# A change to a kernel

A Trainium2 kernel in Tile for eight cores. Each change is traced through the code before it is run; then its result is given, and at the end why.

## The inputs

From the reference program:

~~~python
D_MODEL = 1024
BATCH = 1
SEQ = 1024
DEPTH = 1
GRID_W = 64
WIN_R = 8
WIN_C = 16
NA_HEADS = 8
NA_HEAD_DIM = D_MODEL // 16
NA_WIDTH = NA_HEADS * NA_HEAD_DIM
GLA_HEADS = 4
GLA_DK = D_MODEL // 16
GLA_DV = D_MODEL // 8
GLA_KEY_WIDTH = GLA_HEADS * GLA_DK
GLA_VAL_WIDTH = GLA_HEADS * GLA_DV
GLA_RANK = 16
GLA_TAU = 16.0
HGRN_HEADS = 4
HGRN_DK = 128
HGRN_DV = D_MODEL // 8
HGRN_KEY_WIDTH = HGRN_HEADS * HGRN_DK
HGRN_VAL_WIDTH = HGRN_HEADS * HGRN_DV
CHUNK = 16
N_BRANCHES = 3
PROJ_SIZES = (NA_WIDTH, NA_WIDTH, NA_WIDTH,
              GLA_KEY_WIDTH, GLA_KEY_WIDTH, GLA_VAL_WIDTH, GLA_VAL_WIDTH, 2 * GLA_RANK,
              HGRN_KEY_WIDTH, 2 * HGRN_KEY_WIDTH, HGRN_VAL_WIDTH, HGRN_VAL_WIDTH,
              N_BRANCHES * D_MODEL)
PROJ_WIDTH = sum(PROJ_SIZES)
FFN_HIDDEN = ((8 * D_MODEL // 3 + 255) // 256) * 256
N_MOD = 6
RMS_EPS = 1e-6
NEG_INF = -1e30
F_FLOOR = 1e-30
kernel_name = 'hybrid_na_gla_hgrn2_encoder'
_drawn_inputs = setup_float32
def setup_float32(seed: int = 0) -> dict:
    key = jax.random.key(0)
    ks = jax.random.split(key, 24)
    nrm = lambda k, shape, scale: jax.random.normal(k, shape, jnp.float32) * scale
    return {
        'x': nrm(ks[0], (BATCH, SEQ, D_MODEL), 1.0),
        'c': nrm(ks[1], (BATCH, D_MODEL), 1.0),
        'w_ada': nrm(ks[2], (DEPTH, D_MODEL, N_MOD * D_MODEL), D_MODEL ** -0.5),
        'b_ada': nrm(ks[3], (DEPTH, N_MOD * D_MODEL), 0.02),
        'norm1_w': 1.0 + nrm(ks[4], (DEPTH, D_MODEL), 0.02),
        'w_in': nrm(ks[5], (DEPTH, D_MODEL, PROJ_WIDTH), D_MODEL ** -0.5),
        'na_rpb': nrm(ks[6], (DEPTH, NA_HEADS, 2 * WIN_R - 1, 2 * WIN_C - 1), 0.1),
        'gla_lr_up': nrm(ks[7], (DEPTH, 2, GLA_RANK, GLA_KEY_WIDTH), GLA_RANK ** -0.5),
        'gla_lr_bias': nrm(ks[8], (DEPTH, 2, GLA_KEY_WIDTH), 0.02),
        'gla_norm_w': 1.0 + nrm(ks[9], (DEPTH, GLA_DV), 0.02),
        'hgrn_lb_logits': nrm(ks[10], (DEPTH, 2 * HGRN_KEY_WIDTH), 1.0),
        'hgrn_norm_w': 1.0 + nrm(ks[11], (DEPTH, HGRN_DV), 0.02),
        'w_proj_na': nrm(ks[12], (DEPTH, NA_WIDTH, D_MODEL), NA_WIDTH ** -0.5),
        'w_proj_gla': nrm(ks[13], (DEPTH, GLA_VAL_WIDTH, D_MODEL), GLA_VAL_WIDTH ** -0.5),
        'w_proj_hgrn': nrm(ks[14], (DEPTH, HGRN_VAL_WIDTH, D_MODEL), HGRN_VAL_WIDTH ** -0.5),
        'w_out': nrm(ks[15], (DEPTH, D_MODEL, D_MODEL), D_MODEL ** -0.5),
        'norm2_w': 1.0 + nrm(ks[16], (DEPTH, D_MODEL), 0.02),
        'w_ffn_gate': nrm(ks[17], (DEPTH, D_MODEL, FFN_HIDDEN), D_MODEL ** -0.5),
        'w_ffn_up': nrm(ks[18], (DEPTH, D_MODEL, FFN_HIDDEN), D_MODEL ** -0.5),
        'w_ffn_down': nrm(ks[19], (DEPTH, FFN_HIDDEN, D_MODEL), FFN_HIDDEN ** -0.5),
        'final_norm_w': 1.0 + nrm(ks[20], (D_MODEL,), 0.02),
    }
def setup_float32(seed=0):
    import zlib
    import numpy as np
    out = dict(_drawn_inputs(seed))
    spreads = {}
    factors = {'norm1_w': 4.489,
     'na_rpb': 79.175,
     'gla_lr_bias': 22.076,
     'gla_norm_w': 25.45,
     'hgrn_norm_w': 26.31,
     'norm2_w': 17.354,
     'final_norm_w': 24.605}
    for name, (base, spread) in spreads.items():
        noise = np.random.default_rng([zlib.crc32(name.encode()), seed]).standard_normal(out[name].shape)
        drawn = base * np.exp(spread * noise) if base else spread * noise
        out[name] = __import__('jax').numpy.asarray(drawn.astype(out[name].dtype))
    for name, factor in factors.items():
        out[name] = (out[name] * factor).astype(out[name].dtype)
    return out
def setup_inputs():
    return {k: jnp.asarray(v).astype(jnp.bfloat16) for k, v in setup_float32(0).items()}
~~~

## The kernel

This version passes the check below. Parts that the changes do not touch are left out, as marked.

~~~python
import numpy as np
import ml_dtypes
import concourse.bass as bass
from concourse import mybir
from concourse.kernels.custom_comms.mesh import (
    tile_mesh_allgather_device,
    tile_mesh_alltoall_device,
)
BF = mybir.dt.bfloat16
F32 = mybir.dt.float32
U8 = mybir.dt.uint8
AF = mybir.ActivationFunctionType
OP = mybir.AluOpType
AX = mybir.AxisListType
CORES = ("core_a", "core_b", "hbm")
ALL = [list(range(8))]
D = 1024
FH = 2816
def input_shard_spec():
    return {
        "na_rpb": (None, CORES, None, None),
    }
def _consts():
# ... lines 24 to 29 left out
        for base, n, d0 in ((0, 896, -3), (896, 640, -2)):
# ... lines 31 to 40 left out
    rev = eye[::-1]
# ... lines 42 to 52 left out
    b = ml_dtypes.bfloat16
    return (
        dm.astype(b),
        np.concatenate([eye, rev, f64], 1).astype(b),
        perm.astype(b),
        lm.reshape(128, 192),
        eye,
    )
def kernel(tc, ins, outs):
    nc = tc.nc
    V, S, G, T, SP = nc.vector, nc.scalar, nc.gpsimd, nc.tensor, nc.sync
# ... lines 64 to 70 left out
    mod_g = nc.dram_tensor("mod_g", [4096], F32)
    rp_d = nc.dram_tensor("rp_d", [640], BF)
    pid = nc.partition_id()
    rev = pid // 4
    h4 = pid % 4
    w_in = ins["w_in"][0]
    wv = w_in.rearrange("(k p) n -> p k n", p=128)
    from contextlib import ExitStack
    es = ExitStack()
    with es:
        cst = es.enter_context(tc.sbuf_pool(name="cst", bufs=1))
        pp = es.enter_context(tc.psum_pool(name="pp", bufs=1))
        def bank(dt=F32, n=512):
            return pp.tile([128, n], dt, tag="a", bufs=4, name="ps_a")
        def bank2():
            return pp.tile([128, 640], F32, tag="s2", bufs=2, name="ps_s2")
        NB = 14
        wpool = es.enter_context(tc.sbuf_pool(name="wst", bufs=NB))
        cnt = {"alloc": 0, "rel": 0}
        def slot_tile():
            assert cnt["alloc"] - NB < cnt["rel"], "slot still in use"
            cnt["alloc"] += 1
            return wpool.tile([128, 4096], BF, tag="w", name="w")
        half = cst.tile([128, 16], F32, name="half")
        G.memset(half[:], -0.5)
        dmy = cst.tile([128, 1], F32, name="dmy")
        G.memset(dmy[:], 1.0)
        early = es.enter_context(ExitStack())
        ep = early.enter_context(tc.sbuf_pool(name="early", bufs=1))
        wa = slot_tile()[:, 0:2048].rearrange("p (k n) -> p k n", k=8)
        xr = [slot_tile()[:].rearrange("p (t n) -> p t n", t=4) for _ in range(2)]
        xT = [slot_tile()[:].rearrange("p (k n) -> p k n", k=8) for _ in range(2)]
        wfA = slot_tile()[:].rearrange("p (k n) -> p k n", k=8)
        wfB = slot_tile()[:, 0 : 8 * 336].rearrange("p (k n) -> p k n", k=8)
        wa2 = slot_tile()[:].rearrange("p (k n) -> p k n", k=8)
        wav = ins["w_ada"][0].rearrange("(k p) n -> p k n", p=128)
        man = tc.manual_schedule()
        man.__enter__()
        c8 = ep.tile([8, 128], BF, name="c8")
        SP.dma_start(out=c8[:], in_=ins["c"][0].rearrange("(k p) -> k p", p=128))
        for i in range(2):
            (S if i else SP).dma_start(
                out=wa[:, 4 * i : 4 * i + 4, :], in_=wav[:, 4 * i : 4 * i + 4, bass.ds(pid * 256, 256)]
            )
        idj = cst.tile([128, 384], BF, name="idj")
        G.dma_start(out=idj[:], in_=ij_d[:, :])
        I, J, F64 = idj[:, 0:128], idj[:, 128:256], idj[:, 256:384]
        ba = ep.tile([1, 256], BF, name="ba")
        G.dma_start(out=ba[:], in_=ins["b_ada"][:, bass.ds(pid * 256, 256)])
        eye8 = cst.tile([8, 8], F32, name="eye8")
        G.dma_start(out=eye8[:], in_=eye_d[0:8, 0:8])
        pm = cst.tile([128, 128], BF, name="pm")
        G.dma_start(out=pm[:], in_=perm_d[bass.ds(rev, 1), :, :].rearrange("o p n -> p (o n)"))
        nst = cst.tile([16, 128], BF, name="nst")
        G.dma_start(out=nst[0:8, :], in_=ins["norm1_w"][0].rearrange("(k p) -> k p", p=128))
        G.dma_start(out=nst[8:16, :], in_=ins["norm2_w"][0].rearrange("(k p) -> k p", p=128))
        rp = ep.tile([1, 2, 640], BF, name="rp")
        V.memset(rp[:], 0.0)
        G.dma_start(out=rp[:, 0, 64:529], in_=ins["na_rpb"][0].rearrange("o a b -> o (a b)"))
        lmk = cst.tile([128, 192], U8, name="lmk")
        G.dma_start(out=lmk[:], in_=lm_d[:, :])
        lru = cst.tile([16, 64], BF, name="lru")
# ... lines 133 to 138 left out
        lrb16 = cst.tile([128, 1], BF, name="lrb16")
# ... lines 140 to 147 left out
        G.tensor_tensor(out=dmy[:], in0=dmy[:], in1=half[:, 0:1], op=OP.pow)
        x = ins["x"][0]
        def load_x(t):
            row = rev * (7 - 2 * t) + t
            return SP.dma_start(out=xr[t // 4][:, t % 4, :], in_=x[bass.ds(row * 128, 128), :])
        for t in range(6):
            load_x(t)
        th = ep.tile([8, 128], F32, name="th")
        ca8 = ep.tile([8, 128], BF, name="ca8")
        S.activation(out=th[:], in_=c8[:], func=AF.Sigmoid)
        V.tensor_tensor(out=ca8[:], in0=th[:], in1=c8[:], op=OP.mult)
        psb = bank(BF, 1024)
        T.transpose(out=psb[:, 0:8], in_=ca8[:], identity=idj[0:8, 0:8])
        ca = cst.tile([128, 8], BF, name="ca")
        V.tensor_copy(out=ca[:], in_=psb[:, 0:8])
        ml = ep.tile([1, 256], F32, name="ml")
# ... lines 164 to 166 left out
        cnt["rel"] = 1
        gate = V.tensor_tensor(out=ml[:], in0=ps0[0:1, 0:256], in1=ba[:], op=OP.add)
        mrow = ep.tile([8, 256], F32, name="mrow")
        tile_mesh_allgather_device(tc, mrow[:], ml[:], "R p f -> S (R p) f", replica_groups=ALL)
        def after(inst, dep):
            tc.add_manual_dep(
                inst.ins, dep.ins.name,
                mybir.DependencyInfo(mybir.DependencyClass.Sync, mybir.DependencyReason.DATA),
                reason="bulk loads stay behind the modulation exchange",
            )
        after(load_x(6), gate)
        load_x(7)
        segs = [
            (wfA, 0, 3616 + pid * 128, 128),
            (wfA, 128, 3104 + h4 * 128, 128),
            (wfB, 320, 3072 + rev * 16, 16),
            (wfB, 192, 4640 + h4 * 128, 128),
            (wfB, 64, 2048 + h4 * 128, 128),
            (wfB, 0, 1024 + pid * 64, 64),
            (wfA, 256, 1536 + h4 * 64, 64),
            (wfA, 320, 1792 + h4 * 64, 64),
            (wfA, 384, pid * 64, 64),
            (wfA, 448, 512 + pid * 64, 64),
        ]
        xo = cst.tile([128, D], BF, name="xo")
        for i, (tl, dst, src, n) in enumerate(segs):
            SP.dma_start(out=tl[:, :, dst : dst + n], in_=wv[:, :, bass.ds(src, n)])
            if i == 5:
                SP.dma_start(out=xo[:], in_=x[bass.ds(pid * 128, 128), :])
        ssq = ep.tile([128, 16], F32, name="ssq")
        rst = ep.tile([128, 16], F32, name="rst")
        def rstd(dst, src, n, eps=1e-6):
            G.tensor_scalar(out=src, in0=src, scalar1=1.0 / n, scalar2=eps, op0=OP.mult, op1=OP.add)
            G.tensor_tensor(out=dst, in0=src, in1=half[:, 0 : src.shape[1]], op=OP.pow)
        junk = ep.tile([128, D], BF, name="junk")
        junk2 = ep.tile([128, D], BF, name="junk2")
        def sumsq(eng, src, col):
            if eng is S:
                S.activation(out=junk[:], in_=src, func=AF.Square, accum_out=ssq[:, col : col + 1])
            else:
                V.scalar_tensor_tensor(
                    out=junk2[:], in0=src, scalar=1.0, in1=src, op0=OP.mult, op1=OP.mult,
                    accum_out=ssq[:, col : col + 1],
                )
        xoT = ep.tile([128, 8, 128], BF, name="xoT")
        def trans(src, col, dst, pmat):
            dg = ep.tile([128, 128], BF, name="dg", bufs=4)
            V.tensor_scalar_mul(out=dg[:], in0=pmat, scalar1=rst[:, col : col + 1])
            for g in range(2):
                ps = bank()
                for kk in range(4):
                    k = g * 4 + kk
                    T.matmul(
                        ps[:, kk * 128 : kk * 128 + 128],
                        lhsT=src[:, k * 128 : k * 128 + 128], rhs=dg[:], start=True, stop=True,
                    )
                o = dst(g)
                i = ps[:].rearrange("p (k n) -> p k n", k=4)
                if g == 0 or col % 2:
                    S.copy(out=o, in_=i)
                else:
                    V.tensor_copy(out=o, in_=i)
        def xsrc(t):
            return xo[:] if t == 8 else xr[t // 4][:, t % 4, :]
        def stats(*grp):
            for t in grp:
                sumsq(S if t % 2 else V, xsrc(t), t)
            rstd(rst[:, grp[0] : grp[-1] + 1], ssq[:, grp[0] : grp[-1] + 1], D)
        def xtrans(t):
            trans(xsrc(t), t, lambda g: xT[t // 4][:, g * 4 : g * 4 + 4, (t % 4) * 128 : (t % 4) * 128 + 128], pm[:])
        hT = xT
        def modulate(hf):
            for k in range(8):
                V.tensor_scalar(out=hT[hf][:, k, :], in0=xT[hf][:, k, :], scalar1=A1[:, k : k + 1],
                                scalar2=ab[:, k : k + 1], op0=OP.mult, op1=OP.add)
        stats(0, 1)
        stats(2, 3)
        rfl = rp[:, 0, 64:529]
        rfa = rfl.ap
        V.tensor_copy(
            out=rp[:, 1, 64:529],
            in_=bass.AP(rfl.tensor, rfl.offset + 464, [list(rfa[0]), [-1, 465]]),
        )
        SP.dma_start(out=rp_d[:].rearrange("(o n) -> o n", o=1),
                    in_=rp[:, bass.ds(rev, 1), :].rearrange("p o n -> p (o n)"))
        bia = cst.tile([128, 1536], BF, name="bia")
        braw = cst.tile([128, 896], BF, name="braw")
        msk = cst.tile([128, 1536], BF, name="msk")
        base = rp_d[:]
        for q in range(2):
            SP.dma_start(
                out=braw[q * 64 : q * 64 + 64, :],
                in_=bass.AP(
                    base.tensor,
                    base.offset + (64 + 15 - 63 + (1 - q) * 31),
                    [[1, 64], [31, 14], [1, 64]],
                ),
            )
        SP.dma_start(out=msk[:], in_=dm_d[bass.ds(rev, 1), :, :].rearrange("o p n -> p (o n)"))
        SP.dma_start(out=wa2[:], in_=wav[:, :, bass.ds(2048 + pid * 512, 512)])
        xtrans(0)
        xtrans(1)
        stats(4, 5)
        xtrans(2)
        xtrans(3)
        ab = cst.tile([128, 48], F32, name="ab")
        nwc = cst.tile([128, 16], F32, name="nwc")
        A1 = cst.tile([128, 8], F32, name="A1")
        A2 = cst.tile([128, 8], F32, name="A2")
        psb = bank(BF, 1024)
        T.transpose(out=psb[:, 0:8], in_=nst[0:8, :], identity=idj[0:8, 0:8])
        V.tensor_copy(out=nwc[:, 0:8], in_=psb[:, 0:8])
        ps = bank()
        for j in range(2):
            T.transpose(out=ps[:, j * 8 : j * 8 + 8], in_=mrow[:, j * 128 : j * 128 + 128], identity=eye8[:])
        V.tensor_copy(out=ab[:, 0:16].rearrange("p (r j) -> p j r", j=2),
                      in_=ps[:, 0:16].rearrange("p (j r) -> p j r", j=2))
        V.scalar_tensor_tensor(out=A1[:], in0=ab[:, 8:16], scalar=1.0, in1=nwc[:, 0:8], op0=OP.add, op1=OP.mult)
        modulate(0)
        stats(6, 7)
        xtrans(4)
        xtrans(5)
        xtrans(6)
        xtrans(7)
        modulate(1)
        cnt["rel"] = 3
        stats(8)
        trans(xo[:], 8, lambda g: xoT[:, g * 4 : g * 4 + 4, :], I)
        hoT = cst.tile([128, 8, 128], BF, name="hoT")
        for k in range(8):
            G.tensor_scalar(out=hoT[:, k, :], in0=xoT[:, k, :], scalar1=A1[:, k : k + 1],
                            scalar2=ab[:, k : k + 1], op0=OP.mult, op1=OP.add)
        gv = ins["w_ffn_gate"][0].rearrange("(k p) n -> p k n", p=128)
        uv = ins["w_ffn_up"][0].rearrange("(k p) n -> p k n", p=128)
        dv = ins["w_ffn_down"][0].rearrange("(k p) n -> p k n", p=128)
        wov = ins["w_out"][0].rearrange("(k p) n -> p k n", p=128)
        specs = []
        for c0 in [2560, 5152] + [5664 + 512 * j for j in range(6)]:
            specs.append((wv[:, :, c0 : c0 + 512], 8, 512))
        for n in ("w_proj_na", "w_proj_gla", "w_proj_hgrn"):
            specs.append((ins[n][0].rearrange("(k p) n -> p k n", p=128), 4, D))
        for i in range(2):
            specs.append((wov[:, 4 * i : 4 * i + 4, :], 4, D))
        for j0 in range(0, 22, 4):
            nj = min(4, 22 - j0)
            for vw in (gv, uv):
                specs.append((vw[:, :, j0 * 128 : (j0 + nj) * 128], 8, nj * 128))
        for j0 in range(0, 22, 4):
            nj = min(4, 22 - j0)
            specs.append((dv[:, j0 : j0 + nj, :], nj, D))
        wts = []
        def pump():
            while len(wts) < len(specs) and cnt["alloc"] - NB < cnt["rel"]:
                src, k, n = specs[len(wts)]
                t = slot_tile()[:, 0 : k * n].rearrange("p (k n) -> p k n", k=k)
                SP.dma_start(out=t, in_=src)
                wts.append(t)
        def release(n=1):
            cnt["rel"] += n
            pump()
        pump()
        early.close()
        lin = es.enter_context(ExitStack())
        lp = lin.enter_context(tc.sbuf_pool(name="lin", bufs=1, reuse_waits="tile"))
        W = (1024, 512)
        qr = [lp.tile([128, W[b]], BF, name=f"qr{b}") for b in range(2)]
        qP = [lp.tile([128, W[b]], BF, name=f"qP{b}") for b in range(2)]
        kS = [lp.tile([128, 1024], BF, name=f"kS{b}") for b in range(2)]
        Tl = [{1 << n: lp.tile([128, W[b] >> n], F32, name=f"T{b}_{n}") for n in range(8)} for b in range(2)]
        S32 = [lp.tile([128, 256], BF, name=f"S32{b}") for b in range(2)]
        PT = [lp.tile([128, 8, 128], BF, name=f"PT{b}") for b in range(2)]
        vt = lp.tile([128, 8, 336], BF, name="vt")
# ... lines 339 to 343 left out
        send = cst.tile([128, 8, 320], BF, name="send")
        qz = lp.tile([128, D], BF, name="qz")
        kq = lp.tile([128, D], BF, name="kq")
        G.memset(qz[0:64, :], 0.0)
        nwb = cst.tile([128, 256], BF, name="nwb")
        G.dma_start(out=nwb[:, 0:128], in_=ins["gla_norm_w"][0:1, :].partition_broadcast(128))
        G.dma_start(out=nwb[:, 128:256], in_=ins["hgrn_norm_w"][0:1, :].partition_broadcast(128))
        lrb = cst.tile([128, 1], F32, name="lrb")
        nwh = cst.tile([128, 256], F32, name="nwh")
        def proj(c0, hf):
            ps = bank()
            for k in range(8):
                T.matmul(ps[:], lhsT=wfA[:, k, c0 : c0 + 128], rhs=hT[hf][:, k, :], start=k == 0, stop=k == 7)
            return ps
        ml2 = lp.tile([1, 512], F32, name="ml2")
        ba2 = lp.tile([1, 512], BF, name="ba2")
        G.dma_start(out=ba2[:], in_=ins["b_ada"][:, bass.ds(2048 + pid * 512, 512)])
        mrow2 = lp.tile([8, 512], F32, name="mrow2")
        a = Tl[0][1]
        for hf in range(2):
            sl = slice(hf * 512, hf * 512 + 512)
            ps = proj(0, hf)
            sg = lp.tile([128, 512], F32, tag="sg", name="sg", bufs=2)
            S.activation(out=sg[:], in_=ps[:], func=AF.Sigmoid)
            V.tensor_scalar_max(out=a[:, sl], in0=sg[:], scalar1=1e-30)
            S.activation(out=kS[0][:, sl], in_=ps[:], func=AF.Sigmoid, scale=-1.0)
        for hf in range(2):
            sl = slice(hf * 512, hf * 512 + 512)
            ps = proj(128, hf)
            sg = lp.tile([128, 512], F32, tag="sg", name="sg", bufs=2)
            S.activation(out=sg[:], in_=ps[:], func=AF.Sigmoid)
            V.tensor_tensor(out=qr[0][:, sl], in0=ps[:], in1=sg[:], op=OP.mult)
            V.tensor_tensor(out=qP[0][:, sl], in0=qr[0][:, sl], in1=a[:, sl], op=OP.mult)
        def vproj(c):
            ps = bank()
            for k in range(8):
                T.matmul(ps[:, 0:336], lhsT=hT[c // 4][:, k, (c % 4) * 128 : (c % 4) * 128 + 128],
                         rhs=wfB[:, k, :], start=k == 0, stop=k == 7)
            S.copy(out=vt[:, c, :], in_=ps[:, 0:336])
        def kc(br, c):
            return kS[br][:, c * 128 : c * 128 + 128]
        def qc(src, br, c):
            b0 = c * 128 if br == 0 else (c % 4) * 128
            return src[br][:, b0 : b0 + 128]
        def small(level, src, br):
            ps = bank()
            for c in range(8):
                kk, qq = kc(br, c), qc(src, br, c)
                o = c * 32
                for b in range(4):
                    T.matmul(ps[32 * b : 32 * b + 32, o : o + 32],
                             lhsT=kk[:, 32 * b : 32 * b + 32], rhs=qq[:, 32 * b : 32 * b + 32],
                             start=True, stop=True, tile_position=(0, 32 * b))
            V.copy_predicated(
                out=S32[br][:].rearrange("p (n i) -> p n i", i=32),
# ... lines 399 to 401 left out
        def update(h, br):
            nb = W[br] // (2 * h)
            tl = Tl[br][h]
            tv = tl[:].rearrange("p (n t) -> p n t", t=2)
            qv = qP[br][:].rearrange("p (n t h) -> p n t h", t=2, h=h)[:, :, 1, :]
            V.tensor_tensor(out=qv, in0=qv, in1=tv[:, :, 0:1].to_broadcast([128, nb, h]), op=OP.mult)
            for o in range(1024 // W[br]):
                kv = kS[br][:, o * W[br] : (o + 1) * W[br]].rearrange("p (n t h) -> p n t h", t=2, h=h)[:, :, 0, :]
                V.tensor_tensor(out=kv, in0=kv, in1=tv[:, :, 1:2].to_broadcast([128, nb, h]), op=OP.mult)
            G.tensor_tensor(out=Tl[br][2 * h][:], in0=tv[:, :, 0], in1=tv[:, :, 1], op=OP.mult)
        def lin_levels(br):
            small(0, qr, br)
            yield
            small(1, qP, br)
            yield
            for n in range(4):
                update(1 << n, br)
                small(n + 2, qP, br)
                yield
            update(16, br)
            for b in range(4):
                G.tensor_copy(out=PT[br][32 * b : 32 * b + 32, :, 32 * b : 32 * b + 32],
                              in_=S32[br][32 * b : 32 * b + 32, :].rearrange("p (c i) -> p c i", c=8))
            ps = bank()
            for c in range(8):
                kk, qq = kc(br, c), qc(qP, br, c)
                o = c * 32
                for b in (0, 64):
                    T.matmul(ps[b : b + 32, o : o + 32], lhsT=kk[:, b : b + 32],
                             rhs=qq[:, b + 32 : b + 64], start=True, stop=True, tile_position=(0, b))
            for b in (0, 64):
                S.copy(out=PT[br][b : b + 32, :, b + 32 : b + 64],
                       in_=ps[b : b + 32, 0:256].rearrange("p (c i) -> p c i", c=8))
            yield
            update(32, br)
            ps = bank()
            for c in range(8):
                kk, qq = kc(br, c), qc(qP, br, c)
                T.matmul(ps[0:64, c * 64 : c * 64 + 64], lhsT=kk[:, 0:64], rhs=qq[:, 64:128],
                         start=True, stop=True)
            S.copy(out=PT[br][0:64, :, 64:128], in_=ps[0:64, :].rearrange("p (c i) -> p c i", c=8))
            yield
            update(64, br)
        KT = [lp.tile([128, 8, 128], BF, name=f"KT{b}") for b in range(2)]
        Sb = [lp.tile([128, 8, 128], BF, name=f"Sb{b}") for b in range(2)]
        st = [[lp.tile([128, 128], F32, name=f"st{br}{i}") for i in range(2)] for br in range(2)]
        vs = [slice(192, 320), slice(64, 192)]
        so = [192, 64]
        def lin_out(br):
# ... lines 451 to 455 left out
            for c0, c1 in ((0, 4), (4, 7)):
                ps = bank()
                for c in range(c0, c1):
                    T.matmul(ps[:, (c - c0) * 128 : (c - c0 + 1) * 128], lhsT=KT[br][:, c, :],
                             rhs=vt[:, c, vs[br]], start=True, stop=True)
                for c in range(c0, c1):
                    p = ps[:, (c - c0) * 128 : (c - c0 + 1) * 128]
                    cur, nxt = st[br][c % 2], st[br][(c + 1) % 2]
                    tcol = c if br == 0 else c % 4
                    if c == 0:
                        V.tensor_copy(out=nxt[:], in_=p)
                    else:
                        V.scalar_tensor_tensor(out=nxt[:], in0=cur[:], scalar=Tl[br][128][:, tcol : tcol + 1],
                                               in1=p, op0=OP.mult, op1=OP.add)
                    if br == 1 and c == 3:
                        V.tensor_copy(out=nxt[64:128, :], in_=nxt[0:64, :])
                        V.memset(nxt[0:64, :], 0.0)
                    S.copy(out=Sb[br][:, c + 1, :], in_=nxt[:])
            yield
            for c in range(8):
                ps = bank()
                T.matmul(ps[:, 0:128], lhsT=PT[br][:, c, :], rhs=vt[:, c, vs[br]], start=True, stop=c == 0)
                if c:
                    T.matmul(ps[:, 0:128], lhsT=qc(qP, br, c), rhs=Sb[br][:, c, :], start=False, stop=True)
                slot = rev * (7 - 2 * c) + c
                S.copy(out=send[:, bass.ds(slot, 1), so[br] : so[br] + 128],
                       in_=ps[:, 0:128].unsqueeze(1))
                if c % 4 == 3:
                    yield
        lrT = lp.tile([16, D], BF, name="lrT")
        def gla_qk(hf):
            ps = proj(256, hf)
            o = slice(hf * 64, hf * 64 + 64)
            S.mul(out=qr[1][o, :], in_=ps[0:64, :], mul=0.125)
            V.tensor_copy(out=kS[1][o, hf * 512 : 512 + hf * 512], in_=ps[64:128, :])
        def gla_decay():
            V.tensor_copy(out=lrb[:], in_=lrb16[:])
            psb = bank(BF, 1024)
            for c in range(8):
                T.transpose(out=psb[0:16, c * 128 : c * 128 + 128], in_=vt[:, c, 320:336], identity=I)
            V.tensor_copy(out=lrT[:], in_=psb[0:16, :])
            zp = bank()
            for hf in range(2):
                T.matmul(zp[hf * 64 : hf * 64 + 64, :], lhsT=lru[:],
                         rhs=lrT[:, hf * 512 : hf * 512 + 512], start=True, stop=True)
            za = lp.tile([128, 512], F32, tag="sg", bufs=2, name="za")
            zb = lp.tile([128, 512], F32, tag="sg", bufs=2, name="zb")
            S.activation(out=za[:], in_=zp[:], func=AF.Abs, bias=lrb[:])
            V.tensor_scalar(out=zb[:], in0=zp[:], scalar1=lrb[:], scalar2=0.0, op0=OP.add, op1=OP.min)
            S.activation(out=za[:], in_=za[:], func=AF.Exp, scale=-1.0)
            S.activation(out=za[:], in_=za[:], func=AF.Ln, bias=1.0)
            V.tensor_tensor(out=zb[:], in0=zb[:], in1=za[:], op=OP.subtract)
            S.activation(out=Tl[1][1][:], in_=zb[:], func=AF.Exp, scale=1.0 / 16)
            V.tensor_tensor(out=qP[1][:], in0=qr[1][:], in1=Tl[1][1][:], op=OP.mult)
        def na_qk(hf):
            sl = slice(hf * 512, hf * 512 + 512)
            ps = proj(384, hf)
            S.mul(out=qz[64:128, sl], in_=ps[0:64, :], mul=0.125)
            V.tensor_copy(out=kq[:, sl], in_=ps[:])
        nm = lp.tile([128, 8], F32, name="nm")
        sm = lp.tile([128, 8], F32, name="sm")
        ri = lp.tile([128, 8], F32, name="ri")
        def na_win(t):
            if t < 2:
                return 0, 4, (3 - t) * 128
            if t > 5:
                return 4, 4, (7 - t) * 128
            return t - 2, 5, 896
        naP = {}
        def na_a(t):
# ... lines 526 to 535 left out
            P = lp.tile([128, 640], BF, name="P", bufs=2)
# ... lines 537 to 539 left out
        def na_b(t):
            lo, nk, b0 = na_win(t)
            w = nk * 128
            P = naP[t]
            V.reciprocal(out=ri[:, t : t + 1], in_=sm[:, t : t + 1])
            psb = bank(BF, 1024)
            for j in range(nk):
                T.transpose(out=psb[:, j * 128 : j * 128 + 128], in_=P[:, j * 128 : j * 128 + 128], identity=I)
            Pt = lp.tile([128, 640], BF, name="Pt", bufs=2)
            V.tensor_copy(out=Pt[:, 0:w], in_=psb[:, 0:w])
            naP[t] = Pt
        def na_c(t):
            lo, nk, b0 = na_win(t)
            Pt = naP[t]
            po = bank()
            for j in range(nk):
                T.matmul(po[:, 0:64], lhsT=Pt[:, j * 128 : j * 128 + 128], rhs=vt[:, lo + j, 0:64],
                         start=j == 0, stop=j == nk - 1)
            slot = rev * (7 - 2 * t) + t
            S.mul(out=send[:, bass.ds(slot, 1), 0:64], in_=po[:, 0:64].unsqueeze(1), mul=ri[:, t : t + 1])
        Gt = cst.tile([128, D], BF, name="Gt")
        gt = cst.tile([128, 3072], BF, name="gt")
        def gates(i):
            w = wts[i]
            ps = bank()
            for k in range(8):
                T.matmul(ps[:], lhsT=hoT[:, k, :], rhs=w[:, k, :], start=k == 0, stop=k == 7)
            release()
            if i < 2:
                t1 = cst.tile([128, 512], F32, name="t1")
                S.activation(out=t1[:], in_=ps[:], func=AF.Tanh, scale=0.5)
                V.scalar_tensor_tensor(out=t1[:], in0=t1[:], scalar=1.0, in1=ps[:], op0=OP.add, op1=OP.mult)
                G.tensor_tensor(
                    out=Gt[:, i * 512 : i * 512 + 512].rearrange("p (h n) -> p h n", h=4),
                    in0=t1[:].rearrange("p (h n) -> p h n", h=4),
                    in1=nwh[:, i * 128 : i * 128 + 128].unsqueeze(1).to_broadcast([128, 4, 128]),
                    op=OP.mult,
                )
            else:
                S.activation(out=gt[:, (i - 2) * 512 : (i - 1) * 512], in_=ps[:], func=AF.Tanh, scale=0.5)
        H = lin_levels(0)
        for c in range(8):
            vproj(c)
            next(H)
        gla_qk(0)
        gla_qk(1)
        next(H, None)
        ps0 = bank()
        for k in range(8):
            T.matmul(ps0[0:1, :], lhsT=ca[:, k : k + 1], rhs=wa2[:, k, :], start=k == 0, stop=k == 7)
        V.tensor_tensor(out=ml2[:], in0=ps0[0:1, :], in1=ba2[:], op=OP.add)
        tile_mesh_allgather_device(tc, mrow2[:], ml2[:], "R p f -> S (R p) f", replica_groups=ALL)
        gla_decay()
        V.tensor_tensor(out=bia[:, 0:896], in0=braw[:], in1=msk[:, 0:896], op=OP.min)
        V.tensor_tensor(out=bia[:, 896:1536], in0=braw[:, 128:768], in1=msk[:, 896:1536], op=OP.min)
        V.tensor_scalar_mul(out=nwh[:], in0=nwb[:], scalar1=0.5)
        na_qk(0)
        na_qk(1)
        release(5)
        HO = lin_out(0)
        GL = lin_levels(1)
        next(HO)
        next(GL)
        next(HO)
        next(GL)
        na_a(0)
        next(HO)
        next(GL)
        na_a(1)
        na_b(0)
        next(HO)
        next(GL)
        na_c(0)
        t = 1
        for _ in range(4):
            na_a(t + 1)
            na_b(t)
            next(GL)
            na_c(t)
            t += 1
        next(GL, None)
        psb = bank(BF, 1024)
        T.transpose(out=psb[:, 0:16], in_=nst[:], identity=idj[0:16, 0:16])
        V.tensor_copy(out=nwc[:, 8:16], in_=psb[:, 8:16])
        ps = bank()
        for j in range(4):
            T.transpose(out=ps[:, j * 8 : j * 8 + 8], in_=mrow2[:, j * 128 : j * 128 + 128], identity=eye8[:])
        V.tensor_copy(out=ab[:, 16:48].rearrange("p (r j) -> p j r", j=4),
                      in_=ps[:, 0:32].rearrange("p (j r) -> p j r", j=4))
        V.scalar_tensor_tensor(out=A2[:], in0=ab[:, 32:40], scalar=1.0, in1=nwc[:, 8:16], op0=OP.add, op1=OP.mult)
        G.dma_start(out=mod_g[:].rearrange("(r f) -> r f", r=8), in_=mrow2[:])
        GO = lin_out(1)
        for i in range(4):
            if t < 7:
                na_a(t + 1)
            na_b(t)
            next(GO, None)
            if t >= 6:
                gates(t - 6)
            na_c(t)
            t += 1
            if t > 7:
                break
        for _ in GO:
            pass
        lin.close()
        wk = es.enter_context(tc.sbuf_pool(name="wk", bufs=1, reuse_waits="tile"))
        recv = wk.tile([128, 8, 320], BF, name="recv")
        tile_mesh_alltoall_device(tc, recv[:], send[:], replica_groups=ALL)
        g1b = wk.tile([128, D], F32, name="g1b")
        G.dma_start(out=g1b[:], in_=mod_g[0:1024].rearrange("(o n) -> o n", o=1).partition_broadcast(128))
        g2b = wk.tile([128, D], F32, name="g2b")
        G.dma_start(out=g2b[:], in_=mod_g[3072:4096].rearrange("(o n) -> o n", o=1).partition_broadcast(128))
        fnw = wk.tile([128, D], BF, name="fnw")
# ... lines 654 to 660 left out
        yT = wk.tile([128, 3, 4, 128], BF, name="yT")
        rna = wk.tile([128, 8, 64], BF, name="rna")
        V.tensor_copy(out=rna[:], in_=recv[:, :, 0:64])
        pscs = []
        for br, o in ((0, 64), (1, 192)):
            ps = bank()
            T.matmul(ps[:], lhsT=I, rhs=recv[:, 0:4, o : o + 128], start=True, stop=False)
            T.matmul(ps[:], lhsT=J, rhs=recv[:, 4:8, o : o + 128], start=False, stop=True)
            pscs.append(ps)
        psn = bank()
        for f in range(4):
            T.matmul(psn[:, f * 128 : f * 128 + 128], lhsT=rna[:, 2 * f : 2 * f + 2, :].rearrange("p a b -> p (a b)"),
                     rhs=I if f < 2 else J, start=True, stop=True)
        ss = wk.tile([128, 8], F32, name="ss")
        rs = wk.tile([128, 8], F32, name="rs")
        y = wk.tile([128, D], BF, name="y")
        for br in range(2):
            sq = wk.tile([128, 512], F32, name="sq", bufs=2)
            S.activation(out=sq[:], in_=pscs[br][:], func=AF.Square)
            V.tensor_reduce(out=ss[:, br * 4 : br * 4 + 4], in_=sq[:].rearrange("p (h n) -> p h n", h=4),
                            axis=AX.X, op=OP.add)
            rstd(rs[:, br * 4 : br * 4 + 4], ss[:, br * 4 : br * 4 + 4], 128)
        S.copy(out=yT[:, 0, :, :], in_=psn[:].rearrange("p (k n) -> p k n", k=4))
        mb = {}
        def wproj(b, n):
            sl = slice(n * 512, n * 512 + 512)
            ps = bank()
            for k in range(4):
                T.matmul(ps[:], lhsT=yT[:, b, k, :], rhs=wp[b][:, k, sl], start=k == 0, stop=k == 3)
            m = wk.tile([128, 512], BF, name=f"m{b}{n}")
            V.scalar_tensor_tensor(out=m[:], in0=gt[:, b * 1024 + n * 512 : b * 1024 + n * 512 + 512],
                                   scalar=1.0, in1=ps[:], op0=OP.add, op1=OP.mult)
            mb[b, n] = m
# ... lines 694 to 710 left out
        mT = wk.tile([128, 8, 128], BF, name="mT")
# ... lines 712 to 718 left out
        x1 = wk.tile([128, D], F32, name="x1")
        s2 = wk.tile([128, 8], F32, name="s2")
        jk = wk.tile([128, D], BF, name="jk")
        def resid(ps, n, gb, dst, prev, sc):
            sl = slice(n * 512, n * 512 + 512)
            V.tensor_tensor(out=dst[:, sl], in0=ps, in1=gb[:, sl], op=OP.mult)
            V.tensor_tensor(out=dst[:, sl], in0=dst[:, sl], in1=prev[:, sl], op=OP.add)
            S.activation(out=jk[:, sl], in_=dst[:, sl], func=AF.Square, accum_out=s2[:, sc + n : sc + n + 1])
# ... lines 727 to 733 left out
        V.tensor_tensor(out=s2[:, 2:3], in0=s2[:, 0:1], in1=s2[:, 1:2], op=OP.add)
        rstd(s2[:, 3:4], s2[:, 2:3], D)
        hn = wk.tile([128, D], BF, name="hn")
        V.tensor_scalar_mul(out=hn[:], in0=x1[:], scalar1=s2[:, 3:4])
        psb = bank(BF, 1024)
        for k in range(8):
            T.transpose(out=psb[:, k * 128 : k * 128 + 128], in_=hn[:, k * 128 : k * 128 + 128], identity=I)
        h2 = wk.tile([128, 8, 128], BF, name="h2")
# ... lines 742 to 748 left out
        fT = wk.tile([128, 22, 128], BF, name="fT")
        wi = 13
        for j0 in range(0, 22, 4):
# ... lines 752 to 763 left out
            sgl = wk.tile([128, 512], BF, name="sgl", bufs=2)
# ... lines 765 to 778 left out
        x2 = wk.tile([128, D], F32, name="x2")
        for n in range(2):
            resid(pd[n][:], n, g2b, x2, x1, 4)
        V.tensor_tensor(out=s2[:, 6:7], in0=s2[:, 4:5], in1=s2[:, 5:6], op=OP.add)
        rstd(s2[:, 7:8], s2[:, 6:7], D)
        of = wk.tile([128, D], BF, name="of")
        V.scalar_tensor_tensor(out=of[:], in0=x2[:], scalar=s2[:, 7:8], in1=fnw[:], op0=OP.mult, op1=OP.mult)
# ... lines 786 to 795 left out
~~~

## The check

Each version is built for the chip and then run in the instruction-level simulator with its race detector on. The run must end, and the outputs must be finite and agree with the reference within bounds. A version can fail by a data race, a semaphore race, a deadlock, NaN or inf, wrong values, a read of memory that it has not written, or a refusal by the build. The simulator fills memory that was never written with NaN and refuses most reads of bytes that still belong to an earlier tile. Tile gives a tile its slot at its first write; tiles of one tag take their slots in the order in which the code first writes them, while other ready work may be reordered; a deadlock over slots is found when the kernel is built.

## Change 1, to the kernel above

~~~diff
--- before.py
+++ after.py
@@ -84,7 +84,7 @@
             return pp.tile([128, n], dt, tag="a", bufs=4, name="ps_a")
         def bank2():
             return pp.tile([128, 640], F32, tag="s2", bufs=2, name="ps_s2")
-        NB = 14
+        NB = 13
         wpool = es.enter_context(tc.sbuf_pool(name="wst", bufs=NB))
         cnt = {"alloc": 0, "rel": 0}
         def slot_tile():
@@ -96,7 +96,7 @@
         dmy = cst.tile([128, 1], F32, name="dmy")
         G.memset(dmy[:], 1.0)
         early = es.enter_context(ExitStack())
-        ep = early.enter_context(tc.sbuf_pool(name="early", bufs=1))
+        ep = early.enter_context(tc.sbuf_pool(name="early", bufs=1, side="right"))
         wa = slot_tile()[:, 0:2048].rearrange("p (k n) -> p k n", k=8)
         xr = [slot_tile()[:].rearrange("p (t n) -> p t n", t=4) for _ in range(2)]
         xT = [slot_tile()[:].rearrange("p (k n) -> p k n", k=8) for _ in range(2)]
@@ -199,16 +199,121 @@
             G.tensor_scalar(out=src, in0=src, scalar1=1.0 / n, scalar2=eps, op0=OP.mult, op1=OP.add)
             G.tensor_tensor(out=dst, in0=src, in1=half[:, 0 : src.shape[1]], op=OP.pow)
         junk = ep.tile([128, D], BF, name="junk")
-        junk2 = ep.tile([128, D], BF, name="junk2")
+        xoT = ep.tile([128, 8, 128], BF, name="xoT")
+        junk2 = xoT[:].rearrange("p k n -> p (k n)")
         def sumsq(eng, src, col):
             if eng is S:
                 S.activation(out=junk[:], in_=src, func=AF.Square, accum_out=ssq[:, col : col + 1])
             else:
                 V.scalar_tensor_tensor(
-                    out=junk2[:], in0=src, scalar=1.0, in1=src, op0=OP.mult, op1=OP.mult,
+                    out=junk2, in0=src, scalar=1.0, in1=src, op0=OP.mult, op1=OP.mult,
                     accum_out=ssq[:, col : col + 1],
                 )
         xoT = ep.tile([128, 8, 128], BF, name="xoT")
+        def dgm(col, pmat):
+            dg = ep.tile([128, 128], BF, name="dg", bufs=4)
+            V.tensor_scalar_mul(out=dg[:], in0=pmat, scalar1=rst[:, col : col + 1])
+            return dg
+        def tmm(src, dg):
+            pss = []
+            for g in range(2):
+                ps = bank() if g else bank2()
+                for kk in range(4):
+                    k = g * 4 + kk
+                    T.matmul(
+                        ps[:, kk * 128 : kk * 128 + 128],
+                        lhsT=src[:, k * 128 : k * 128 + 128], rhs=dg[:], start=True, stop=True,
+                    )
+                pss.append(ps)
+            return pss
+        def evac(pss, col, dst):
+            for g in range(2):
+                i = pss[g][:, 0:512].rearrange("p (k n) -> p k n", k=4)
+                if g == 0 or col % 4 == 3:
+                    S.copy(out=dst(g), in_=i)
+                else:
+                    V.tensor_copy(out=dst(g), in_=i)
+        def xsrc(t):
+            return xo[:] if t == 8 else xr[t // 4][:, t % 4, :]
+        def stats(*grp):
+            for t in grp:
+                sumsq(S if t % 2 else V, xsrc(t), t)
+            rstd(rst[:, grp[0] : grp[-1] + 1], ssq[:, grp[0] : grp[-1] + 1], D)
+        def xdst(t):
+            return lambda g: xT[t // 4][:, g * 4 : g * 4 + 4, (t % 4) * 128 : (t % 4) * 128 + 128]
+        hT = xT
+        def modulate(hf):
+            for k in range(8):
+                if k % 8 in (3, 6, 7):
+                    S.activation(out=hT[hf][:, k, :], in_=xT[hf][:, k, :], func=AF.Identity,
+                                 scale=A1[:, k : k + 1], bias=ab[:, k : k + 1])
+                else:
+                    V.tensor_scalar(out=hT[hf][:, k, :], in0=xT[hf][:, k, :], scalar1=A1[:, k : k + 1],
+                                    scalar2=ab[:, k : k + 1], op0=OP.mult, op1=OP.add)
+        stats(0, 1)
+        stats(2, 3)
+        rfl = rp[:, 0, 64:529]
+        rfa = rfl.ap
+        d0, d1 = dgm(0, pm[:]), dgm(1, pm[:])
+        p0, p1 = tmm(xsrc(0), d0), tmm(xsrc(1), d1)
+        d2, d3 = dgm(2, pm[:]), dgm(3, pm[:])
+        evac(p0, 0, xdst(0))
+        evac(p1, 1, xdst(1))
+        p2, p3 = tmm(xsrc(2), d2), tmm(xsrc(3), d3)
+        stats(4, 5)
+        evac(p2, 2, xdst(2))
+        evac(p3, 3, xdst(3))
+        ab = cst.tile([128, 48], F32, name="ab")
+        nwc = cst.tile([128, 16], F32, name="nwc")
+        A1 = cst.tile([128, 8], F32, name="A1")
+        A2 = cst.tile([128, 8], F32, name="A2")
+        psb = bank(BF, 1024)
+        T.transpose(out=psb[:, 0:16], in_=nst[:], identity=idj[0:16, 0:16])
+        V.tensor_copy(out=nwc[:], in_=psb[:, 0:16])
+        ps = bank()
+        for j in range(2):
+            T.transpose(out=ps[:, j * 8 : j * 8 + 8], in_=mrow[:, j * 128 : j * 128 + 128], identity=eye8[:])
+        V.tensor_copy(out=ab[:, 0:16].rearrange("p (r j) -> p j r", j=2),
+                      in_=ps[:, 0:16].rearrange("p (j r) -> p j r", j=2))
+        V.scalar_tensor_tensor(out=A1[:], in0=ab[:, 8:16], scalar=1.0, in1=nwc[:, 0:8], op0=OP.add, op1=OP.mult)
+        modulate(0)
+        V.tensor_copy(
+            out=rp[:, 1, 64:529],
+            in_=bass.AP(rfl.tensor, rfl.offset + 464, [list(rfa[0]), [-1, 465]]),
+        )
+        segs = [
+            (wfA, 0, 3616 + pid * 128, 128),
+            (wfA, 128, 3104 + h4 * 128, 128),
+            (wfB, 320, 3072 + rev * 16, 16),
+            (wfB, 192, 4640 + h4 * 128, 128),
+            (wfB, 64, 2048 + h4 * 128, 128),
+            (wfB, 0, 1024 + pid * 64, 64),
+            (wfA, 256, 1536 + h4 * 64, 64),
+            (wfA, 320, 1792 + h4 * 64, 64),
+            (wfA, 384, pid * 64, 64),
+            (wfA, 448, 512 + pid * 64, 64),
+        ]
+        xo = cst.tile([128, D], BF, name="xo")
+        for i, (tl, dst, src, n) in enumerate(segs):
+            SP.dma_start(out=tl[:, :, dst : dst + n], in_=wv[:, :, bass.ds(src, n)])
+            if i == 5:
+                SP.dma_start(out=xo[:], in_=x[bass.ds(pid * 128, 128), :])
+        ssq = ep.tile([128, 16], F32, name="ssq")
+        rst = ep.tile([128, 16], F32, name="rst")
+        def rstd(dst, src, n, eps=1e-6):
+            G.tensor_scalar(out=src, in0=src, scalar1=1.0 / n, scalar2=eps, op0=OP.mult, op1=OP.add)
+            G.tensor_tensor(out=dst, in0=src, in1=half[:, 0 : src.shape[1]], op=OP.pow)
+        junk = ep.tile([128, D], BF, name="junk")
+        xoT = ep.tile([128, 8, 128], BF, name="xoT")
+        junk2 = xoT[:].rearrange("p k n -> p (k n)")
+        def sumsq(eng, src, col):
+            if eng is S:
+                S.activation(out=junk[:], in_=src, func=AF.Square, accum_out=ssq[:, col : col + 1])
+            else:
+                V.scalar_tensor_tensor(
+                    out=junk2, in0=src, scalar=1.0, in1=src, op0=OP.mult, op1=OP.mult,
+                    accum_out=ssq[:, col : col + 1],
+                )
         def trans(src, col, dst, pmat):
             dg = ep.tile([128, 128], BF, name="dg", bufs=4)
             V.tensor_scalar_mul(out=dg[:], in0=pmat, scalar1=rst[:, col : col + 1])
@@ -264,38 +369,26 @@
             )
         SP.dma_start(out=msk[:], in_=dm_d[bass.ds(rev, 1), :, :].rearrange("o p n -> p (o n)"))
         SP.dma_start(out=wa2[:], in_=wav[:, :, bass.ds(2048 + pid * 512, 512)])
-        xtrans(0)
-        xtrans(1)
-        stats(4, 5)
-        xtrans(2)
-        xtrans(3)
-        ab = cst.tile([128, 48], F32, name="ab")
-        nwc = cst.tile([128, 16], F32, name="nwc")
-        A1 = cst.tile([128, 8], F32, name="A1")
-        A2 = cst.tile([128, 8], F32, name="A2")
-        psb = bank(BF, 1024)
-        T.transpose(out=psb[:, 0:8], in_=nst[0:8, :], identity=idj[0:8, 0:8])
-        V.tensor_copy(out=nwc[:, 0:8], in_=psb[:, 0:8])
-        ps = bank()
-        for j in range(2):
-            T.transpose(out=ps[:, j * 8 : j * 8 + 8], in_=mrow[:, j * 128 : j * 128 + 128], identity=eye8[:])
-        V.tensor_copy(out=ab[:, 0:16].rearrange("p (r j) -> p j r", j=2),
-                      in_=ps[:, 0:16].rearrange("p (j r) -> p j r", j=2))
-        V.scalar_tensor_tensor(out=A1[:], in0=ab[:, 8:16], scalar=1.0, in1=nwc[:, 0:8], op0=OP.add, op1=OP.mult)
-        modulate(0)
-        stats(6, 7)
-        xtrans(4)
-        xtrans(5)
-        xtrans(6)
-        xtrans(7)
-        modulate(1)
-        cnt["rel"] = 3
-        stats(8)
-        trans(xo[:], 8, lambda g: xoT[:, g * 4 : g * 4 + 4, :], I)
+        def half1():
+            d4, d5 = dgm(4, pm[:]), dgm(5, pm[:])
+            stats(6, 7)
+            p4, p5 = tmm(xsrc(4), d4), tmm(xsrc(5), d5)
+            evac(p4, 4, xdst(4))
+            evac(p5, 5, xdst(5))
+            d6, d7 = dgm(6, pm[:]), dgm(7, pm[:])
+            p6, p7 = tmm(xsrc(6), d6), tmm(xsrc(7), d7)
+            evac(p6, 6, xdst(6))
+            evac(p7, 7, xdst(7))
+            modulate(1)
+            cnt["rel"] = 3
         hoT = cst.tile([128, 8, 128], BF, name="hoT")
-        for k in range(8):
-            G.tensor_scalar(out=hoT[:, k, :], in0=xoT[:, k, :], scalar1=A1[:, k : k + 1],
-                            scalar2=ab[:, k : k + 1], op0=OP.mult, op1=OP.add)
+        def own():
+            stats(8)
+            d8 = dgm(8, I)
+            evac(tmm(xo[:], d8), 8, lambda g: xoT[:, g * 4 : g * 4 + 4, :])
+            for k in range(8):
+                G.tensor_scalar(out=hoT[:, k, :], in0=xoT[:, k, :], scalar1=A1[:, k : k + 1],
+                                scalar2=ab[:, k : k + 1], op0=OP.mult, op1=OP.add)
         gv = ins["w_ffn_gate"][0].rearrange("(k p) n -> p k n", p=128)
         uv = ins["w_ffn_up"][0].rearrange("(k p) n -> p k n", p=128)
         dv = ins["w_ffn_down"][0].rearrange("(k p) n -> p k n", p=128)
@@ -324,8 +417,6 @@
         def release(n=1):
             cnt["rel"] += n
             pump()
-        pump()
-        early.close()
         lin = es.enter_context(ExitStack())
         lp = lin.enter_context(tc.sbuf_pool(name="lin", bufs=1, reuse_waits="tile"))
         W = (1024, 512)
@@ -360,15 +451,13 @@
         G.dma_start(out=ba2[:], in_=ins["b_ada"][:, bass.ds(2048 + pid * 512, 512)])
         mrow2 = lp.tile([8, 512], F32, name="mrow2")
         a = Tl[0][1]
-        for hf in range(2):
+        def hgrn_proj(hf):
             sl = slice(hf * 512, hf * 512 + 512)
             ps = proj(0, hf)
             sg = lp.tile([128, 512], F32, tag="sg", name="sg", bufs=2)
             S.activation(out=sg[:], in_=ps[:], func=AF.Sigmoid)
             V.tensor_scalar_max(out=a[:, sl], in0=sg[:], scalar1=1e-30)
             S.activation(out=kS[0][:, sl], in_=ps[:], func=AF.Sigmoid, scale=-1.0)
-        for hf in range(2):
-            sl = slice(hf * 512, hf * 512 + 512)
             ps = proj(128, hf)
             sg = lp.tile([128, 512], F32, tag="sg", name="sg", bufs=2)
             S.activation(out=sg[:], in_=ps[:], func=AF.Sigmoid)
@@ -489,7 +578,6 @@
             S.mul(out=qr[1][o, :], in_=ps[0:64, :], mul=0.125)
             V.tensor_copy(out=kS[1][o, hf * 512 : 512 + hf * 512], in_=ps[64:128, :])
         def gla_decay():
-            V.tensor_copy(out=lrb[:], in_=lrb16[:])
             psb = bank(BF, 1024)
             for c in range(8):
                 T.transpose(out=psb[0:16, c * 128 : c * 128 + 128], in_=vt[:, c, 320:336], identity=I)
@@ -577,10 +665,23 @@
                 )
             else:
                 S.activation(out=gt[:, (i - 2) * 512 : (i - 1) * 512], in_=ps[:], func=AF.Tanh, scale=0.5)
+        hgrn_proj(0)
+        half1()
+        pump()
+        vproj(0)
+        vproj(1)
+        hgrn_proj(1)
         H = lin_levels(0)
-        for c in range(8):
+        next(H)
+        next(H)
+        for c in range(2, 8):
             vproj(c)
             next(H)
+        own()
+        V.tensor_copy(out=lrb[:], in_=lrb16[:])
+        V.tensor_tensor(out=bia[:, 0:896], in0=braw[:], in1=msk[:, 0:896], op=OP.min)
+        V.tensor_tensor(out=bia[:, 896:1536], in0=braw[:, 128:768], in1=msk[:, 896:1536], op=OP.min)
+        V.tensor_scalar_mul(out=nwh[:], in0=nwb[:], scalar1=0.5)
         gla_qk(0)
         gla_qk(1)
         next(H, None)
@@ -590,9 +691,6 @@
         V.tensor_tensor(out=ml2[:], in0=ps0[0:1, :], in1=ba2[:], op=OP.add)
         tile_mesh_allgather_device(tc, mrow2[:], ml2[:], "R p f -> S (R p) f", replica_groups=ALL)
         gla_decay()
-        V.tensor_tensor(out=bia[:, 0:896], in0=braw[:], in1=msk[:, 0:896], op=OP.min)
-        V.tensor_tensor(out=bia[:, 896:1536], in0=braw[:, 128:768], in1=msk[:, 896:1536], op=OP.min)
-        V.tensor_scalar_mul(out=nwh[:], in0=nwb[:], scalar1=0.5)
         na_qk(0)
         na_qk(1)
         release(5)
@@ -643,6 +741,7 @@
         for _ in GO:
             pass
         lin.close()
+        early.close()
         wk = es.enter_context(tc.sbuf_pool(name="wk", bufs=1, reuse_waits="tile"))
         recv = wk.tile([128, 8, 320], BF, name="recv")
         tile_mesh_alltoall_device(tc, recv[:], send[:], replica_groups=ALL)
~~~

### Trace

1. Hunks, in order.
   - `NB` goes 14 to 13 (tag "w").
   - Pool "early" moves to `side="right"`.
   - `junk2` becomes a view of a new `xoT` tile; the old `xoT = ep.tile(...)` context line stays below it.
   - A long block is added: `dgm`, `tmm`, `evac`, `xsrc`, `stats`, `xdst`, `modulate`, calls for row tiles 0 to 5, the modulation transposes, `modulate(0)`, and then a second copy of `segs`, `xo`, the weight DMAs, `ssq`, `rst`, `rstd`, `junk`, `xoT`, `junk2`, `sumsq`.
   - The old `xtrans` calls go, replaced by `half1()` and `own()`; `pump()` and `early.close()` move.
   - The two HGRN projection loops merge into `hgrn_proj(hf)`.
   - `lrb`, `bia`, `nwh` writes move earlier, and the call order changes.
   - `early.close()` lands after `lin.close()`.

2. Weight slots. Eight `slot_tile()` calls come first: wa, xr0, xr1, xT0, xT1, wfA, wfB, wa2. `half1()` sets `cnt["rel"] = 3`, so `pump()` allocates while alloc - 13 < 3, up to 16, giving 8 specs. Tiles 14 to 16 need three freed slots: wa (last read by the modulation matmul), xr0 (last read by the repeated `stats(2, 3)`) and xr1 (last read by `tmm(xsrc(7), d7)` inside `half1`), all before `pump()`. `release(5)` then covers xT0, xT1, wfA, wfB, wa2, whose last readers `vproj(7)`, `na_qk(0)`, `na_qk(1)` and the `wa2` matmul are issued earlier. `gates(0)` needs only `wts[0]`, already loaded. No slot cycle appears.

3. PSUM. `tmm` takes one `bank2()` and one `bank()`. Tag "s2" has 2 buffers of 2560 B, two banks each; tag "a" has 4 banks: 8 in all. p0 and p1 hold both s2 slots; `evac(p0...)` and `evac(p1...)` come before `p2, p3 = tmm(...)`. In `half1`, p4 and p5 are evacuated before p6 and p7. Each matmul writes columns 0 to 511 of its tile, one 2 KiB bank. The "dg" tag has 4 buffers: d0 to d3 are live, and d4 reuses d0 after the matmuls of p0. This closes.

4. Operands. `modulate` in the added block uses `S.activation(... func=AF.Identity, scale=A1[...], bias=ab[...])`. The Trainium skill's ScalarE page allows scale and bias as per-partition pointers and lists identity among the cheap filler functions. `A1`, `ab` and `nwc` are written just above `modulate(0)`. The `nst` transpose is 16 rows with `idj[0:16, 0:16]`, into bf16 PSUM from bf16, and both halves of `nst` come from DMAs issued early. Legal.

5. The repeated block: which names are rebound? `segs`, `xo`, `ssq`, `rst`, `rstd`, `junk`, `xoT`, `junk2`, `sumsq`. The unchanged text that follows then redefines `xsrc`, `stats`, `modulate` (the old all-Vector form) and runs `stats(0, 1)` and `stats(2, 3)` again. Helpers `dgm`, `tmm`, `evac`, `xdst` come from the added block, but as nested functions they look up `rst` and so on when called.

6. Does the second `xo` hang? Tag "xo" has one buffer. The first `xo` is written by a DMA and never read; the second's DMA follows that write. Later `own()` reads the second. The weight DMAs rewrite `wfA` and `wfB` with identical values, ordered as write after write. Three `xoT` tiles: the first is junk for the early stats, the second is never written so takes no slot, the third serves the later stats and then `own()`. Order of first writes is consistent, so no deadlock.

7. Is half 0 damaged by the repeat? `xtrans(0..3)` is gone and `modulate(0)` runs once. The second `stats(0, 1)` and `stats(2, 3)` only read `xr`. Harmless.

8. Now `rst`, by column. First `rst` tile: `stats(0, 1)` writes 0:2, `stats(2, 3)` writes 2:4, and `stats(4, 5)` writes 4:6; `dgm(0..3)` read it. Then `rst = ep.tile([128, 16], F32, name="rst")` runs again: a new tile of the same one-buffer tag. Into it, `stats(0, 1)` writes 0:2 and `stats(2, 3)` writes 2:4. The old line `stats(4, 5)` between the `xtrans` calls is deleted, and no other copy stands after the rebinding.

9. `half1()` opens with `d4, d5 = dgm(4, pm[:]), dgm(5, pm[:])`, and `dgm` reads `scalar1=rst[:, col : col + 1]`. At that call `rst` is the second tile, so columns 4 and 5 are read. Writers of that tile by then: columns 0:4 only. `stats(6, 7)` comes one line later and writes 6:8. Nothing writes 4:6 at any point. Could the old values stand in? With one buffer, the second tile takes the slot the first had, so bytes 16 to 23 of each partition still carry the first tile's rstd. Those bytes belong to the earlier tile, and a read of them is refused; in a fresh place they would be NaN fill. Either way the access is to unwritten memory of that tile.

10. Column 8 by contrast: `own()` runs `stats(8)` before `dgm(8, I)`, so that read is covered.

11. Other moves. `hgrn_proj(0)` and `vproj(0)`, `vproj(1)` need only `hT[0]`, modulated already. `hgrn_proj(1)` follows `half1()`, and `H` starts after it, so `small(0, qr, br)` sees both halves. `bia` reads `braw` and `msk`, loaded earlier; `nwh` reads `nwb`, filled by DMAs. Each is ordered by tile dependencies.

12. Space. One fewer weight slot frees 8192 B. "early" now lives beside "lin": c8 256, ba 512, rp 2560, th 512, ca8 256, ml 1024, mrow 1024, ssq 64, rst 64, junk 2048, xoT 2048, dg 1024, about 11.4 KB. Net growth is about 3.2 KB. Some lin lines are left out, so the total cannot be formed; a refusal for space stays possible but unproven. The repeated tiles add none, since they share tags.

13. Weighing. The read of `rst` columns 4 and 5 in `half1()` happens on every schedule, since no writer exists in the program text. Races, deadlock and operand legality found nothing; space is a residual doubt. The expected first failure is the read of bytes that the second `rst` tile never wrote.

Verdict before the run: it reads memory that it has not written, or goes out of bounds (chance of passing: 4 in 100).

### Result

The version read memory that it had not written, or went out of bounds.

~~~text
concourse.bass_interp.WorkerFailure: Worker process crashed during simulation: 1 (exit code 1), 2 (exit code 1), 3 (exit code 1), 4 (exit code 1), 5 (exit code 1), 6 (exit code 1), 7 (exit code 1), 8 (exit code 1)
Worker 1 raised RuntimeError: Attempt to read data for sbuf tensor rst_307 (id: 46) accessed memory that's potentially conflicting with
- rst_201 (line 197, id: 33)
(The other workers' errors are in this exception's `raised`, and on stderr.)
~~~

## Trying a fix

Step 9 found it: `rst_307` is the repeated `rst`, its columns 4 and 5 unwritten, and `rst_201` (line 197) holds the real values. The slip is the whole pasted block, so the repeat, the old helpers after it and the stray second `xoT` go.

~~~diff
--- before.py
+++ after.py
@@ -210,5 +210,4 @@
                     accum_out=ssq[:, col : col + 1],
                 )
-        xoT = ep.tile([128, 8, 128], BF, name="xoT")
         def dgm(col, pmat):
             dg = ep.tile([128, 128], BF, name="dg", bufs=4)
@@ -278,75 +277,4 @@
         V.scalar_tensor_tensor(out=A1[:], in0=ab[:, 8:16], scalar=1.0, in1=nwc[:, 0:8], op0=OP.add, op1=OP.mult)
         modulate(0)
-        V.tensor_copy(
-            out=rp[:, 1, 64:529],
-            in_=bass.AP(rfl.tensor, rfl.offset + 464, [list(rfa[0]), [-1, 465]]),
-        )
-        segs = [
-            (wfA, 0, 3616 + pid * 128, 128),
-            (wfA, 128, 3104 + h4 * 128, 128),
-            (wfB, 320, 3072 + rev * 16, 16),
-            (wfB, 192, 4640 + h4 * 128, 128),
-            (wfB, 64, 2048 + h4 * 128, 128),
-            (wfB, 0, 1024 + pid * 64, 64),
-            (wfA, 256, 1536 + h4 * 64, 64),
-            (wfA, 320, 1792 + h4 * 64, 64),
-            (wfA, 384, pid * 64, 64),
-            (wfA, 448, 512 + pid * 64, 64),
-        ]
-        xo = cst.tile([128, D], BF, name="xo")
-        for i, (tl, dst, src, n) in enumerate(segs):
-            SP.dma_start(out=tl[:, :, dst : dst + n], in_=wv[:, :, bass.ds(src, n)])
-            if i == 5:
-                SP.dma_start(out=xo[:], in_=x[bass.ds(pid * 128, 128), :])
-        ssq = ep.tile([128, 16], F32, name="ssq")
-        rst = ep.tile([128, 16], F32, name="rst")
-        def rstd(dst, src, n, eps=1e-6):
-            G.tensor_scalar(out=src, in0=src, scalar1=1.0 / n, scalar2=eps, op0=OP.mult, op1=OP.add)
-            G.tensor_tensor(out=dst, in0=src, in1=half[:, 0 : src.shape[1]], op=OP.pow)
-        junk = ep.tile([128, D], BF, name="junk")
-        xoT = ep.tile([128, 8, 128], BF, name="xoT")
-        junk2 = xoT[:].rearrange("p k n -> p (k n)")
-        def sumsq(eng, src, col):
-            if eng is S:
-                S.activation(out=junk[:], in_=src, func=AF.Square, accum_out=ssq[:, col : col + 1])
-            else:
-                V.scalar_tensor_tensor(
-                    out=junk2, in0=src, scalar=1.0, in1=src, op0=OP.mult, op1=OP.mult,
-                    accum_out=ssq[:, col : col + 1],
-                )
-        def trans(src, col, dst, pmat):
-            dg = ep.tile([128, 128], BF, name="dg", bufs=4)
-            V.tensor_scalar_mul(out=dg[:], in0=pmat, scalar1=rst[:, col : col + 1])
-            for g in range(2):
-                ps = bank()
-                for kk in range(4):
-                    k = g * 4 + kk
-                    T.matmul(
-                        ps[:, kk * 128 : kk * 128 + 128],
-                        lhsT=src[:, k * 128 : k * 128 + 128], rhs=dg[:], start=True, stop=True,
-                    )
-                o = dst(g)
-                i = ps[:].rearrange("p (k n) -> p k n", k=4)
-                if g == 0 or col % 2:
-                    S.copy(out=o, in_=i)
-                else:
-                    V.tensor_copy(out=o, in_=i)
-        def xsrc(t):
-            return xo[:] if t == 8 else xr[t // 4][:, t % 4, :]
-        def stats(*grp):
-            for t in grp:
-                sumsq(S if t % 2 else V, xsrc(t), t)
-            rstd(rst[:, grp[0] : grp[-1] + 1], ssq[:, grp[0] : grp[-1] + 1], D)
-        def xtrans(t):
-            trans(xsrc(t), t, lambda g: xT[t // 4][:, g * 4 : g * 4 + 4, (t % 4) * 128 : (t % 4) * 128 + 128], pm[:])
-        hT = xT
-        def modulate(hf):
-            for k in range(8):
-                V.tensor_scalar(out=hT[hf][:, k, :], in0=xT[hf][:, k, :], scalar1=A1[:, k : k + 1],
-                                scalar2=ab[:, k : k + 1], op0=OP.mult, op1=OP.add)
-        stats(0, 1)
-        stats(2, 3)
-        rfl = rp[:, 0, 64:529]
-        rfa = rfl.ap
         V.tensor_copy(
             out=rp[:, 1, 64:529],
~~~

With one `rst` tile, `stats(4, 5)` fills the columns that `half1()` reads, and 6:8 and 8 are written before their readers. Every removed tile shared a tag, so no space is added to a version that already built. `junk2` and `xoT` become one tile, with `stats(8)` writing it before the evacuation. The remaining risk is a race or value fault later in the reordered projections that the early crash hid; slot and PSUM counts show none. Chance of passing: 86 in 100.

The patched version passed the check.

The run confirms that one `rst` tile, with columns 4:6 written by `stats(4, 5)`, is enough, and that nothing later in the run fails. The patch cures the fault and gives up nothing of the change; only repeated work and old helpers go. `stats(4, 5)` at the head of `half1()` would be another place, untested. Deleting the stray `xoT` was not tested alone, and the patched version was not run on a chip.

## Why change 1 failed

The deciding rule is the check's: most reads of bytes that still belong to an earlier tile are refused, and `dgm`'s read of `rst` is one of them. Before the change `rst` was bound once, and `stats(4, 5)` stood before the first read of columns 4:6.

On a chip the read would find the first tile's column 4, the right value, since VectorE's first write to the new `ssq` waits for the old `ssq`'s release, and so for the GpSimd steps of `stats(4, 5)`, and nothing rewrites 4:6. So only the checker objects (not run).

The trace in hindsight. Steps 8 and 9 decided it.

Step 7 is false where it says the second stats "only read `xr`. Harmless." They also write `ssq`, the junk tiles and columns 0:4 of the new `rst`, and that first write is what takes the slot from the tile holding columns 4:6. Step 8 itself records the writes to 0:4. Step 3 is loose in saying that each matmul writes columns 0 to 511: each writes 128 columns, and the four of a group together fill 0 to 511; its bank count stands.

Recounted and right: 8 specs at the first `pump()`, 8 PSUM banks, 11392 B in the printed "early" tiles, 3200 B net growth.

The space doubt of step 12 is settled: the failing version was built and ran. The patched version keeps the slot count, the right-hand pool and the moved calls, so those passed too, together. With the old all-Vector `modulate` gone, `modulate(1)` uses the form of the change, with ScalarE for k of 3, 6 and 7, as `modulate(0)` already did.

To carry over. When a change binds the name of a tile again, whatever its number of buffers, list, for each later read through that name, which columns were written after the rebinding; a write into the earlier tile of that name does not count.
